# A change to a kernel

A Trainium2 kernel in raw Bass. Each change is traced through the code before it is run; then its result is given, and at the end why.

## The inputs

From the reference program:

~~~python
D_MODEL = 1024
BATCH = 1
SEQ = 256
DEPTH = 1
CTX_LEN = 256
GRID_W = 64
HEAD_DIM = 64
GQA_HEADS = 8
GQA_KV_HEADS = 2
GQA_GROUP = GQA_HEADS // GQA_KV_HEADS
DIFF_HEADS = 4
DIFF_V_DIM = 2 * HEAD_DIM
MIX_WIDTH = GQA_HEADS * HEAD_DIM + DIFF_HEADS * DIFF_V_DIM
A_Q_COLS = GQA_HEADS * HEAD_DIM
A_KV_COLS = GQA_KV_HEADS * HEAD_DIM
B_QK_COLS = DIFF_HEADS * 2 * HEAD_DIM
B_V_COLS = DIFF_HEADS * DIFF_V_DIM
QKV_COLS = A_Q_COLS + 2 * A_KV_COLS + 2 * B_QK_COLS + B_V_COLS
Q_BLOCK = 128
ROPE_THETA = 10000.0
N_EXPERTS = 32
TOP_K = 4
D_FF = D_MODEL
SWIGLU_ALPHA = 1.702
SWIGLU_LIMIT = 7.0
EXPERT_BLOCK = 128
N_MOD = 6
EPS = 1e-6
DEPTH_2 = 2
N_MIXERS = 2
N_RET = (DEPTH_2 + 1) // 2
N_S5 = DEPTH_2 // 2
RET_HEADS = 4
RET_DK = D_MODEL // RET_HEADS
RET_DV = 2 * RET_DK
RET_QK = RET_HEADS * RET_DK
RET_V = RET_HEADS * RET_DV
RET_PROJ = 2 * RET_QK + 2 * RET_V
RET_CHUNK = 128
ROPE_BASE = 10000.0
S5_GROUP = 16
S5_GROUPS = D_MODEL // S5_GROUP
S5_STATE = 64
def setup_inputs(seed=0):
    out = dict(first_inputs(seed))
    for name, value in second_inputs(seed + 1).items():
        if name != "x":
            out[name + "_2"] = value
    return out
def setup_inputs(seed=0):
    import zlib
    import numpy as np
    out = dict(_drawn_inputs(seed))
    spreads = {}
    factors = {'g_attn': 3.538,
     'gqa_q_norm': 8.0,
     'gqa_k_norm': 8.0,
     'b_router': 3.978,
     'b_in': 8.0,
     'b_out': 8.0,
     's5_lam_re_2': 64.0,
     's5_log_dt_2': 16.211,
     's5_b_re_2': 25.743,
     's5_b_im_2': 24.979,
     's5_c_re_2': 23.706,
     's5_c_im_2': 28.024,
     'ffn_conv_b_2': 5.172,
     'final_norm_g_2': 7.944,
     'diff_subln': 3.825,
     's5_lam_im_2': 5.839}
    for name, (base, spread) in spreads.items():
        noise = np.random.default_rng([zlib.crc32(name.encode()), seed]).standard_normal(out[name].shape)
        drawn = base * np.exp(spread * noise) if base else spread * noise
        out[name] = __import__('jax').numpy.asarray(drawn.astype(out[name].dtype))
    for name, factor in factors.items():
        out[name] = (out[name] * factor).astype(out[name].dtype)
    return out
~~~

## The kernel

This version passes the check below. Parts that the changes do not touch are left out, as marked.

~~~python
from contextlib import ExitStack
import numpy as np
import concourse.bass as bass
from concourse import mybir
F32 = mybir.dt.float32
I32 = mybir.dt.int32
U32 = mybir.dt.uint32
ALU = mybir.AluOpType
ACT = mybir.ActivationFunctionType
AX_X = mybir.AxisListType.X
P = 128
T = 256
TT = T // P
D = 1024
KD = D // P
# ... lines 16 to 35 left out
EARLY_ROUT = 2
# ... lines 37 to 55 left out
BANK = 512
# ... lines 57 to 82 left out
def constants():
# ... lines 84 to 107 left out
    put("fold", p[:, None] % CAP == np.arange(CAP)[None])
    half = P
    put("inv_freq", np.float32(10000.0) ** (-np.arange(half, dtype=np.float32) / half))
    put("in_mask", np.stack([(p // GROUP) % 2 == g for g in range(2)], 1))
    put("state_mask", np.stack([p // STATE == g for g in range(2)], 1))
    put("eps", np.full((P, 1), EPS))
    lag = t[None, None, :] - (p[:, None, None] + P * np.arange(2)[None, :, None])
    decay = np.zeros((P, RET_HEADS, 2, T))
    for h in range(RET_HEADS):
        log_gamma = np.log1p(-2.0 ** (-5.0 - h))
        decay[:, h] = np.where(lag >= 0, np.exp(log_gamma * np.maximum(lag, 0)), 0.0) / 16.0
    put("decay", decay)
# ... lines 120 to 138 stand in the diff
    steps = [("rs", 0)]
    for h in range(RET_HEADS):
        steps += [("ada2", 1, 4 + h), ("ro", h, 0), ("ro", h, 1)]
        if h < RET_HEADS - 1:
            steps += [("rs", h + 1), ("rvar", h)]
    return steps + [("cols", 7), ("rout", 0), ("rvar", RET_HEADS - 1), ("rout", 1)]
RET_STEPS = retention_steps()
def plan():
    chunks, slabs, bank, use = {}, {}, {}, {}
    uses = [0] * 4
    turn = {"among": (0, 1, 2, 3), "next": 0}
    def take_turns(*banks):
        turn.update(among=banks, next=0)
    def chunk(*keys):
        for k in keys:
            assert k not in chunks
            chunks[k] = len(chunks)
            b = turn["among"][turn["next"] % len(turn["among"])]
            bank[k], use[k] = b, uses[b]
            uses[b] += 1
            turn["next"] += 1
    def slab(key, n):
        for i in range(n):
            chunk((key, i))
        slabs[key] = len(chunks)
    chunk(("norm", 1))
    for key in MOD_KEYS[:4]:
        slab(key, 0)
    chunk(("cols", 0))
    chunk(("qa", 0), ("norm", 0), ("qa", 1))
    slabs["qa"] = len(chunks)
    slab("kva", 2)
    for key in SUMMED[:2]:
        slab(key, 0)
    slab("qb", 2)
    for key in SUMMED[2:5]:
        slab(key, 0)
    slab("kb", 4)
    for key in SUMMED[5:]:
        slab(key, 0)
    for t in range(KEY_TILES):
        chunk(("vb", t), *(("rope", i) for i in ROPES_AFTER[t]))
    slabs["vb"] = len(chunks)
    rope_uses = list(uses)
    take_turns(2, 3)
    ended = [2]
    for t in range(STEPS):
        for group in ended:
            chunk(("cols", group))
# ... lines 188 to 201 stand in the diff
        slab(key, 0)
    slab(("rq", 0), 2)
    chunk(("cols", 6))
    slab(("rq", 1), 2)
    for s in range(2):
        slab(("rk", s), 2)
    for s in range(4):
        slab(("rv", s), 2)
    for s in range(4):
        slab(("rg", s), 2)
    for step in RET_STEPS:
        if step[0] == "rout":
            continue
        if step[0] == "ada2":
            slab(step, 0)
        else:
            chunk(step)
    for s in range(4):
        slab(("rout", s), 0 if s < EARLY_ROUT else 1)
    def ffn(layer):
        if layer == 0:
            slab(MOD_KEYS[32], 0)
        chunk(("norm", 5 + 2 * layer))
        if layer == 0:
            for key in MOD_KEYS[33:]:
                slab(key, 0)
        for s in range(11):
            slab(("up", layer, s), 2)
            if layer == 0 and s == 0:
                chunk(("cols", 8))
        for s in range(8):
            slab(("down", layer, s), 1)
    ffn(0)
    chunk(("norm", 6))
    for s in range(2):
        slab(("s5in", s), 2)
    chunk(*(("s5y", part) for part in range(S5_PARTS)))
    for s in range(4):
        slab(("glu", s), 2)
    ffn(1)
    chunk(("norm", 8))
# ... lines 243 to 259 left out
    for key in SLAB_KEYS[SLABS_1:]:
# ... lines 261 to 280 left out
def transformer_blocks_kernel(nc, small, const, xT, cT, pos, w_ada, w_qkv, w_o, w_router, w_in,
# ... lines 282 to 284 left out
    with ctx:
# ... lines 286 to 296 left out
        mod2 = sb("mod2", [P, 2, 48])
        aff = sb("aff", [P, 8, KD])
# ... lines 299 to 303 left out
        psum = ctx.enter_context(nc.psum_tensor("psum", [P, 8, BANK], F32))
# ... lines 305 to 337 left out
        mix = h_all[:, :, 0:T]
# ... lines 339 to 455 left out
        acc_ready = sem("acc_ready")
# ... lines 457 to 462 left out
        affine_ready = sem("affine_ready")
# ... lines 464 to 478 left out
        probs_ready = sem("probs_ready")
# ... lines 480 to 562 left out
        def cols(w, n0, n1):
            return w[:, n0:n1].rearrange("(k p) n -> p k n", p=P)
        def source(key):
            kind, s = (key, 0) if isinstance(key, str) else (key[0], key[-1])
            if kind == "ada":
                return cols(w_ada, BANK * s, BANK * s + BANK)
            if kind == "ada2":
                return cols(w_ada2[key[1]], BANK * s, BANK * s + BANK)
            if kind in QKV_COLS:
                return cols(w_qkv, *QKV_COLS[kind])
            if kind in ("wo0", "wo1"):
                n = int(kind[2])
                return cols(w_o, BANK * n, BANK * n + BANK)
            if kind in ("rq", "rk", "rv", "rg"):
                n = {"rq": 0, "rk": 2, "rv": 4, "rg": 8}[kind] + s
                return cols(w_ret, BANK * n, BANK * n + BANK)
            if kind == "rout":
                return w_rout[s]
            if kind == "up":
                return cols(w_up[key[1]], BANK * s, BANK * s + BANK)
            if kind == "down":
                return w_down[key[1], s]
            if kind == "s5in":
                return cols(w_s5in, BANK * s, BANK * s + BANK)
            assert kind == "glu"
            return cols(w_glu, BANK * s, BANK * s + BANK)
# ... lines 589 to 595 left out
        def slab(key):
            return in_ring(SLOT[key], source(key))
# ... lines 598 to 609 left out
        def copied(eng, key):
            eng.wait_ge(acc_free[BANK_OF[key]], USE[key] + 1)
        EARLY_KEYS = [("rout", s) for s in range(EARLY_ROUT)]
        def slab_left(eng, key):
            if key in SUMMED:
                eng.wait_ge(mod_summed, SUMMED.index(key) + 1)
            elif key in MOD_NUMBER:
                eng.wait_ge(rows_used, MOD_NUMBER[key] + 1)
            elif key in EARLY_KEYS:
# ... lines 619 to 622 left out
        for t in range(STEPS):
# ... lines 624 to 634 left out
        NORMS = {
# ... lines 636 to 638 left out
            3: (x, h2, 3, mod2[:, 0, 0:8]),
            5: (x, h2, 4, mod2[:, 0, 24:32]),
            6: (x, h2, 5, mod2[:, 1, 0:8]),
            7: (x, h2, 6, mod2[:, 1, 24:32]),
# ... lines 643 to 658 left out
        def rows_copy(group):
            return max(group, 1)
        def rows_of(group):
            return rows[:, (group + 1) % 2, :] if group < 6 else turned_rows[group - 6]
        block = ctx.enter_context(nc.Block())
        @block.sync
        def _(sp):
# ... lines 666 to 677 left out
            for n, key in enumerate(SLAB_KEYS[:SLABS_1]):
                if n >= RING:
                    slab_left(sp, SLAB_KEYS[n - RING])
                load(n, source(key))
                if n == 4:
                    sp.dma_start(ctx_x, cT.rearrange("(k p) t -> p k t", p=P)).then_inc(ctx_in, 16)
                if n == 5:
                    sp.dma_start(smalls[:, SMALL_FIRST:], small[:, SMALL_FIRST:]).then_inc(small_rest_in, 16)
                if n == 11:
                    sp.dma_start(consts[:, CONST_FIRST:at_decay], const[:, CONST_FIRST:at_decay]
                                 ).then_inc(const_rest_in, 16)
                if n == 17:
# ... lines 690 to 696 stand in the diff
                    read_ready(sp, ("htok", 3))
                    for kk, out in enumerate(early_w[1]):
                        sp.dma_start(out, expert_source(1, 1)[:, kk, :]).then_inc(early_in[1], 16)
                if q < RING:
                    slab_left(sp, SLAB_KEYS[SLABS_1 + q - RING])
                else:
                    sp.wait_ge(moe.rows_done, 1 if q < 8 else 3)
                load(SLABS_1 + q, expert_source(j % 2, j // 2))
            with sp.Fori(1, PAIRS) as i:
                for j in range(12):
                    if j < 2:
                        sp.wait_ge(moe.product_ready, i * 6 - 2)
                    elif j < 4:
                        sp.wait_ge(moe.rows_done, i * 4)
                    elif j < 6:
# ... lines 712 to 717 left out
            def last_pair_left(j):
                if j < 2:
                    sp.wait_ge(moe.product_ready, 6 * PAIRS - 2)
                elif j < 4:
# ... lines 722 to 737 left out
            for n, key in enumerate(SLAB_KEYS[SLABS_1:]):
# ... lines 739 to 741 left out
                elif isinstance(FREED[key], int):
# ... lines 743 to 752 left out
        def _(pe):
# ... lines 754 to 764 left out
            def features(key, rhs, per_chunk, k_tiles=KD, m_tiles=4, first=None, within=None):
                arrived(key)
                w = slab(key)
# ... lines 768 to 783 left out
            def tokens(key, lhs, n_tok, width, at=0, first_chunk=0):
                w = slab(key)
# ... lines 786 to 791 left out
            def norm(i):
                begin(("norm", i))
                for k in range(KD):
                    pe.wait_ge(squares_ready, squares(i, k))
                    ins = nc.tensor.matmul(half(("norm", i), 0), con("ones"), sq[:, k, :],
# ... lines 797 to 800 left out
            def modulation_rows(key):
                group, s = MOD_NUMBER[key] // 4, MOD_NUMBER[key] % 4
                b = ROWS_BANK[group]
                arrived(key)
                w = slab(key)
                for k in range(KD):
                    q = k % 4
                    at = cond32[:, k, 6 - 2 * s:38 - 2 * s] if key[0] == "ada" else cond32_2[:, k, 3 - s:35 - s]
                    ins = nc.tensor.matmul(psum[32 * q:32 * q + 32, b, :], at, w[:, k, :],
                                           start=(s == 0 and k < 4), stop=(s == 3 and k >= 4))
                ins.then_inc(rows_used, 1)
            def summed_rows():
                pe.wait_ge(mod_summed, len(SUMMED))
                for n in range(len(SUMMED)):
                    q = n % 4
                    nc.tensor.matmul(psum[32 * q:32 * q + 32, ROWS_BANK[2], :], unit[:, 7 - n:39 - n],
                                     mod_sums[n // 4][:, n % 4, :], start=(n < 4), stop=(n >= 4)
                                     ).then_inc(rows_used, 1)
            def modulation_cols(group):
                key = ("cols", group)
                begin(key)
                pe.wait_ge(rows_copied, rows_copy(group))
                for m in range(4):
                    ins = nc.tensor.matmul(bank(key)[:, 8 * m:8 * m + 8], rows_of(group)[:, m * P:m * P + P],
                                           con("pick"), start=True, stop=True)
                end(ins)
            pe.wait_ge(const_in, 16)
            norm(1)
            pe.wait_ge(cond_ready, 2)
            for key in MOD_KEYS[:4]:
                modulation_rows(key)
            modulation_cols(0)
            features("qa", lambda k: h_all[:, k, T:N_KEYS], 2, first=h_tiles(1), within=lambda: norm(0))
            pe.wait_ge(h_ready, 16)
            arrived("kva")
            w = slab("kva")
# ... lines 837 to 856 left out
            w = slab("vb")
            for t in range(KEY_TILES):
# ... lines 859 to 865 left out
                for i in ROPES_AFTER[t]:
                    begin(("rope", i))
                    if i in (0, 1, 4):
                        pe.wait_ge(q_normed, 3)
                    elif i < 4:
                        copied(pe, ("qb", i - 2))
                    else:
                        copied(pe, ("kb", i - 5))
                    src = flat(q_all[:, 2 * i:2 * i + 2, :]) if i < 4 else k_all[:, i - 4, T:N_KEYS]
                    end(nc.tensor.matmul(bank(("rope", i))[:, 0:src.shape[-1]], con("rope_perm"), src,
                                         start=True, stop=True))
# ... lines 877 to 890 stand in the diff
            def turn(n, maps):
                pe.wait_ge(scaled_ready, maps[-1] + 1)
                if n >= 2:
                    pe.wait_ge(pt_ready, n - 1)
                elif n == 1:
                    pe.wait_ge(rows_copied, rows_copy(2))
                for kt in range(KEY_TILES):
                    ins = nc.tensor.transpose(psum[:, 6 + n % 2, kt * P:kt * P + P],
                                              probs[:, maps[0] % 4, kt * P:kt * P + P], con("ident"))
                ins.then_inc(pt_written, 1)
            def values_a(i):
                key = ("oa", i)
                begin(key)
                pe.wait_ge(pt_ready, 4 * i + 4)
                if i == 0:
                    copied(pe, ("kva", 1))
                for kt in range(KEY_TILES):
                    for a in range(2):
                        ins = nc.tensor.matmul(half(key, 0)[a * HD:a * HD + HD], v_all[:, kt, a * HD:a * HD + HD],
                                               turned_at(2 * i, a)[:, kt, :],
                                               start=(kt == 0), stop=(kt == KEY_TILES - 1))
                end(ins)
            def values_b(j):
                key = ("ob", j)
                begin(key)
                pe.wait_ge(pt_ready, 18 + 2 * j)
                if j == 0:
                    for i in range(4):
                        copied(pe, ("vb", i))
                for kt in range(KEY_TILES):
                    ins = nc.tensor.matmul(half(key, 0), v_all[:, kt, P * (j + 1):P * (j + 1) + P],
                                           turned_at(8 + 2 * j, 0)[:, kt, :],
                                           start=(kt == 0), stop=(kt == KEY_TILES - 1))
                end(ins)
            scores(0)
# ... lines 926 to 947 stand in the diff
                if k0 == 0 and m % 2 == 0:
                    begin(key)
                for k in range(k0, k1):
                    ins = nc.tensor.matmul(half(key, m % 2), wo[n][:, k, m * P:m * P + P], mix[:, k, :],
                                           start=(k == 0 and m % 2 == 0), stop=(k == KD - 1 and m % 2 == 1))
                if k1 == KD and m % 2:
                    end(ins)
            arrived("wo0")
            for i in range(4):
                copied(pe, ("oa", i))
            for m in range(4):
                wo_tile(0, m, 0, 4)
            for i in range(2):
                pe.wait_ge(qk_square, 3 + i)
                nc.tensor.matmul(psum[:, 4 + i, :], con("ones"), flat(sq[:, 2 * i:2 * i + 2, :]),
                                 start=True, stop=True).then_inc(onorm_ready, 1)
# ... lines 964 to 974 stand in the diff
                for k in range(KD):
                    if t == 0:
                        pe.wait_ge(h_ready, H_BASE[2] + k + 1)
                    ins = nc.tensor.matmul(bank(("router", 0))[:, t * E:t * E + E],
                                           h_moe[:, k, t * P:t * P + P], w_rt[:, k, :],
                                           start=(k == 0), stop=(k == KD - 1))
            end(ins)
            for c in range(4):
                begin(("htok", c))
                for m in range(4):
                    k = 4 * (c % 2) + m
                    ins = nc.tensor.transpose(bank(("htok", c))[:, m * P:m * P + P],
                                              h_moe[:, k, (c // 2) * P:(c // 2) * P + P], con("ident"))
                end(ins)
            begin(("pos", 0))
            pe.wait_ge(mask_ready, 1)
            b = bank(("pos", 0))
            nc.tensor.matmul(b[:, 0:E], con("before"), mask[:, 0, :], start=True, stop=True)
            nc.tensor.matmul(b[:, E:2 * E], con("ones"), mask[:, 0, :], start=True, stop=False)
            nc.tensor.matmul(b[:, E:2 * E], con("before"), mask[:, 1, :], start=False, stop=True)
            nc.tensor.matmul(b[:, 2 * E:3 * E], con("ones"), mask[:, 0, :], start=True, stop=False)
            end(nc.tensor.matmul(b[:, 2 * E:3 * E], con("ones"), mask[:, 1, :], start=False, stop=True))
            begin(("gates", 0))
            pe.wait_ge(mask_ready, 2)
            for t in range(TT):
                ins = nc.tensor.matmul(bank(("gates", 0))[0:E, t * P:t * P + P], gate[:, t, :],
                                       con("ident"), start=True, stop=True)
            end(ins)
# ... lines 1003 to 1008 stand in the diff
                for c in range(2):
                    for m in range(4):
                        k = 4 * c + m
                        for t in range(TT):
                            ins = nc.tensor.matmul(psum[:, c, m * P:m * P + width],
                                                   h_tok[:, t, k * P:k * P + P], sel[:, t, 0:width],
                                                   start=(t == 0), stop=(t == TT - 1))
                    ins.then_inc(s.gather_ready, 1)
            def scatter(s, at, free_at):
                for c in range(4):
                    pe.wait_ge(s.x_free[c % 2], free_at + c // 2)
# ... lines 1020 to 1081 left out
            copied(pe, ("gates", 0))
# ... lines 1083 to 1086 left out
                    ins.then_inc(bout_ready, 1)
            def tile_in_ring(j, k_tiles, kk):
                return in_rows(slot_at(MOE_0 + j), k_tiles)[:, kk, :]
            def first_full(j):
                if j in (2, 3):
                    pe.wait_ge(early_in[j - 2], 16 * (j - 1))
                else:
                    n = SLABS_1 + j if j < 2 else MOE_0 + j
                    pe.wait_ge(ring_full[slot_at(n)], 16 * (n // RING + 1))
            def first_tile(j, k_tiles, kk):
                if j == 2:
                    return early_w[0][:, kk, :]
                if j == 3:
                    return early_w[1][kk]
                return in_rows(slot_at(SLABS_1 + j if j < 2 else MOE_0 + j), k_tiles)[:, kk, :]
            experts(moe, 2, 0, first_full, first_tile)
            with pe.Fori(1, PAIRS) as i:
                def full(j):
                    n = MOE_0 + j
                    pe.wait_ge(ring_full[slot_at(n)], i * 32 + 16 * (n // RING + 1))
                experts(moe, 2, i, full, tile_in_ring)
            pe.wait_ge(over_ready, 1)
            n_jobs = pe.value_load(jobs[0:1, MAX_JOBS + 2:MAX_JOBS + 3], min_val=0, max_val=MAX_JOBS)
            with pe.If(n_jobs > 0):
                with pe.Fori(0, n_jobs) as i:
                    experts(moe, 1, i + PAIRS, lambda j: pe.wait_ge(again_full[j], i * 16 + 16), tile_in_ring)
            last_scatter(moe, n_jobs + PAIRS)
            begin(("norm", 3))
            for k in range(KD):
                pe.wait_ge(squares_ready, squares(3, k))
                nc.tensor.matmul(half(("norm", 3), 0), con("ones"), sq[:, k, :], start=(k == 0), stop=(k == KD - 1))
# ... lines 1118 to 1120 left out
            for key in MOD_KEYS[24:28]:
                modulation_rows(key)
            features(("rq", 0), lambda k: h2[:, k, :], 2, first=h_tiles(3))
            modulation_cols(6)
# ... lines 1125 to 1133 left out
            def rout_tiles(s, k0, k1):
                w = slab(("rout", s))
# ... lines 1136 to 1140 left out
            for step in RET_STEPS:
# ... lines 1142 to 1147 left out
                if kind == "ada2":
                    modulation_rows(step)
                    continue
                if kind == "cols":
                    modulation_cols(step[1])
# ... lines 1153 to 1159 left out
                elif kind == "ro":
# ... lines 1161 to 1209 left out
            def ffn(layer):
                if layer == 0:
                    pe.wait_ge(rout_added, 1)
                    modulation_rows(MOD_KEYS[32])
                norm(5 + 2 * layer)
                if layer == 0:
                    turn_b()
                    for key in MOD_KEYS[33:]:
                        modulation_rows(key)
                for s in range(11):
                    features(("up", layer, s), lambda k: h2[:, k, :], 2,
                             first=h_tiles(5 + 2 * layer) if s == 0 else None)
                    if layer == 0 and s == 0:
                        modulation_cols(8)
# ... lines 1224 to 1229 left out
            norm(6)
            sum_k()
            def chunk_inputs(part):
                copied(pe, (("s5in", part // 2), part % 2))
# ... lines 1234 to 1261 left out
            def s5_features(s, c, first=None):
                key = ("s5in", s)
                begin((key, c))
                for m in range(2):
                    for k in range(KD):
# ... lines 1267 to 1269 left out
                        ins = nc.tensor.matmul(half((key, c), m), slab(key)[:, k, at:at + P], h2[:, k, :],
# ... lines 1271 to 1285 left out
            def glu_part(keys, part):
                for key in keys:
# ... lines 1288 to 1290 left out
                    for k in (2 * part, 2 * part + 1):
                        for m in range(2):
                            at = P * (2 * c + m)
                            ins = nc.tensor.matmul(half(key, m), slab(("glu", s))[:, k, at:at + P], y5[:, k, :],
# ... lines 1295 to 1308 left out
            norm(8)
        @block.scalar
        def _(act):
            own = Steps(act, act_step)
            def norm(i):
# ... lines 1314 to 1316 left out
                elif i == 0:
                    act.wait_ge(ctx_in, 16)
                    read_ready(act, ("norm", 1))
# ... lines 1320 to 1322 left out
                for n in range(4):
                    if i == 3:
                        act.wait_ge(x_moe, n + 1)
                    for key in NORM_AFTER[i][n] if i in NORM_AFTER else []:
                        copied(act, key)
# ... lines 1328 to 1342 left out
            def apply(i):
                guess(("norm", i), rstd[:, 0, :], T, D, guess_ready)
                scale_and_shift(i)
            def scale_and_shift(i):
# ... lines 1347 to 1354 left out
                act.wait_ge(affine_ready, AFFINE[i])
                for k in range(KD):
                    act.wait_ge(normed_ready, 4 * norm_turn(i) + k // 2 + 1)
                    nc.scalar.activation(out[:, k, :], out[:, k, :], ACT.Identity,
                                         scale=aff[:, row, k:k + 1], bias=shift[:, k:k + 1]
                                         ).then_inc(h_ready, 1)
            def copy_rows(group):
                if group == 2:
                    act.wait_ge(q_normed, 3)
                elif group == 3:
                    act.wait_ge(q_ready, 9)
                elif group < 6 and group:
                    read_ready(act, ("cols", group - 2))
                act.wait_ge(rows_used, 4 * group + 4)
                nc.scalar.activation(rows_of(group), psum[:, ROWS_BANK[group], :], ACT.Copy).then_inc(rows_copied, 1)
# ... lines 1370 to 1376 left out
            norm(1)
            guess(("norm", 1), rstd[:, 0, :], T, D, guess_ready)
            copy_rows(0)
            scale_and_shift(1)
            norm(0)
            act.wait_ge(normed_ready, 4)
            guess(("norm", 0), rstd[:, 0, :], T, D, guess_ready)
# ... lines 1384 to 1386 left out
            def copy(key, out, width=BANK, scale=1.0):
                read_ready(act, key)
                src = bank(key)[:, 0:width]
                if len(out.shape) == 3:
                    src = src.rearrange("p (a b) -> p a b", b=out.shape[2])
                read_done(nc.scalar.activation(out, src, ACT.Copy, scale=scale), key)
            copy(("qa", 0), q_all[:, 0:2, :])
            copy(("qa", 1), q_all[:, 2:4, :])
            copy(("kva", 0), k_all[:, 0, :])
            for key in (("qa", 0), ("qa", 1), ("kva", 0)):
                copied(act, key)
            nc.scalar.activation(sq[:, 0:4, :], q_all[:, 0:4, :], ACT.Square).then_inc(qk_square, 1)
            nc.scalar.activation(flat(sq[:, 4:6, :]), k_all[:, 0, :], ACT.Square).then_inc(qk_square, 1)
            copy(("kva", 1), v_all[:, :, 0:P])
            copy(("qb", 0), q_all[:, 4:6, :])
            copy(("qb", 1), q_all[:, 6:8, :])
            for i in range(4):
                copy(("kb", i), k_all[:, 1 + i, :])
            act.wait_ge(qknorm_ready, 3)
            guesses([(y, psum[:, 4 + i, :]) for i, y in enumerate(QK_RSTD)], HD, qk_guess)
            for i in range(4):
                if i == 3:
                    copy_rows(2)
                copy(("vb", i), v_all[:, i, P:P + BANK])
            def probabilities(u):
# ... lines 1412 to 1414 left out
                nc.scalar.activation(probs[:, u % 4, :], psum[:, 4 + u % 2, :], ACT.Exp,
                                     bias=soft[:, u, 0:1], scale=ATT_SCALE, accum_out=soft[:, u, 1:2]
                                     ).then_inc(probs_ready, 1)
            def copy_turned(t, a):
                n = turns_of(t)[a][0]
                act.wait_ge(pt_written, n + 1)
                if t % 2 == 0:
                    if 4 <= t < 8:
                        read_ready(act, ("oa", t // 2 - 2))
                    elif t >= 8:
                        read_ready(act, ("oa", 2 if t < 12 else 3))
                b = t % 2
# ... lines 1427 to 1437 stand in the diff
                copy_values(t)
                for a in range(2):
                    if t + 1 < STEPS:
                        probabilities(2 * t + 2 + a)
                    if a < len(turns_of(t)):
# ... lines 1443 to 1449 stand in the diff
                nc.scalar.activation(sq[:, 2 * i:2 * i + 2, :], mix[:, 4 + 2 * i:6 + 2 * i, :], ACT.Square
                                     ).then_inc(qk_square, 1)
            act.wait_ge(onorm_ready, 2)
# ... lines 1453 to 1458 stand in the diff
                copy(("htok", c), h_tok[:, c // 2, BANK * (c % 2):BANK * (c % 2) + BANK])
            read_ready(act, ("gates", 0))
            read_done(nc.scalar.activation(gates_t[0:E, :], bank(("gates", 0))[0:E, 0:T], ACT.Copy), ("gates", 0))
            def copy_bank(s, out, src, signal):
                nc.scalar.activation(out, src, ACT.Copy).then_inc(signal, 1)
            def gathered(s, halves, base):
                width = CAP * halves
                for c in range(2):
                    act.wait_ge(s.gather_ready, base + (c + 1))
                    copy_bank(s, x_e[:, 4 * c:4 * c + 4, 0:width],
                              psum[:, c, :].rearrange("p (a b) -> p a b", b=P)[:, :, 0:width], s.x_copied)
            def experts(s, halves, i):
# ... lines 1471 to 1492 left out
            norm(3)
# ... lines 1494 to 1498 left out
            copy_rows(6)
# ... lines 1500 to 1502 left out
            for s in range(4):
                for t in range(TT):
# ... lines 1505 to 1508 left out
                    copied(act, key)
# ... lines 1510 to 1516 left out
                elif s == 1:
                    act.wait_ge(s5_dt, 2)
                    nc.scalar.activation(s5[:, 1, :], s5[:, 1, :], ACT.Exp).then_inc(s5_exp, 1)
                elif s == 2:
# ... lines 1521 to 1535 left out
            for step in RET_STEPS:
                kind, h = step[0], step[1]
                if kind == "ada2":
                    for group in groups_ending([step]):
                        copy_rows(group)
                elif kind == "ro":
# ... lines 1542 to 1550 left out
                    copy(step, ro_of[h % 2][:, 2 * c:2 * c + 2, :])
                elif kind == "rvar":
# ... lines 1553 to 1569 left out
            def ffn(layer):
                norm(5 + 2 * layer)
                apply(5 + 2 * layer)
                if layer == 0:
# ... lines 1574 to 1577 left out
                    copy_rows(8)
                w = sml("conv_w").rearrange("p (l c k) -> p l c k", l=2, c=3)[:, layer]
                b = sml("conv_b").rearrange("p (l k) -> p l k", l=2)[:, layer]
                for s in range(11):
                    for c in range(2):
                        n = 2 * s + c
                        key = (("up", layer, s), c)
                        if n < 11:
                            copy(key, val[:, 2 * n:2 * n + 2, :])
# ... lines 1587 to 1612 left out
            norm(6)
# ... lines 1614 to 1650 left out
            for s in range(2):
                for c in range(2):
                    copy((("glu", s), c), gl[:, 4 * s + 2 * c:4 * s + 2 * c + 2, :], scale=0.25)
# ... lines 1654 to 1661 left out
            norm(8)
            apply(8)
        @block.vector
        def _(dve):
# ... lines 1666 to 1674 left out
            def norm(i):
                src, out, row, _ = NORMS[i]
                key = ("norm", i)
                read_ready(dve, key)
                read_done(refine(half(key, 0), rstd[:, 0, :], rstd[:, 1, :], rstd[:, 2, :], D, guess_ready, norm_turn(i) + 1), key)
                copied(dve, key)
# ... lines 1681 to 1692 left out
            def modulation(group):
                key = ("cols", group)
                read_ready(dve, key)
                at = 16 * (group % 3)
                if group == 2:
                    src = bank(key)[:, 0:32].rearrange("p (m n) -> p n m", n=8)
                    out = mod[:, 16:48, 0].rearrange("p (n m) -> p n m", m=4)
                    b = sml("b_ada")[:, 16:48].rearrange("p (n m) -> p n m", m=4)
                    ins = V.tensor_tensor(out, src, b, ALU.add)
                elif group == 0:
                    src = bank(key)[:, 0:32].rearrange("p (m s c) -> p s m c", s=4, c=2)
                    out = mod[:, at:at + 16, :].rearrange("p (s m) c -> p s m c", m=4)
                    b = sml("b_ada")[:, at:at + 16].rearrange("p (s m) -> p s m", m=4)
                    ins = V.tensor_tensor(out, src, b.unsqueeze(3).to_broadcast([P, 4, 4, 2]), ALU.add)
                else:
                    layer = group // 3 - 1
                    src = bank(key)[:, 0:32].rearrange("p (m n) -> p n m", n=8)[:, 0:4, :]
                    out = mod2[:, layer, at:at + 16].rearrange("p (s m) -> p s m", m=4)
                    b = sml("b_ada2")[:, 48 * layer + at:48 * layer + at + 16].rearrange("p (s m) -> p s m", m=4)
                    ins = V.tensor_tensor(out, src, b, ALU.add)
                read_done(ins, key)
            dve.wait_ge(const_in, 16)
            norm(1)
            modulation(0)
            copied(dve, ("cols", 0))
            dve.wait_ge(dve_step, own.n)
            own.mark(V.scalar_tensor_tensor(out=aff[:, 0, :], in0=mod[:, 8:16, 1], scalar=1.0, in1=sml("g_attn"),
                                            op0=ALU.add, op1=ALU.mult))
            V.scalar_tensor_tensor(out=aff[:, 1, :], in0=mod[:, 8:16, 0], scalar=1.0, in1=sml("g_attn"),
                                   op0=ALU.add, op1=ALU.mult).then_inc(affine_ready, 1)
            norm(0)
# ... lines 1724 to 1732 left out
            for n, key in enumerate(SUMMED):
                dve.wait_ge(ring_full[SLOT[key]], FULL[key])
                w, out = slab(key), mod_sums[n // 4][:, n % 4, :]
# ... lines 1736 to 1753 left out
            for n_done, i in enumerate(i for after in ROPES_AFTER for i in after):
# ... lines 1755 to 1767 left out
                copied(dve, key)
# ... lines 1769 to 1774 left out
            def factor(u):
                dve.wait_ge(probs_ready, u + 1)
# ... lines 1777 to 1786 left out
            maximum(0)
            maximum(1)
            factor(0)
            factor(1)
            ended = [2]
            for t in range(STEPS):
                if t + 1 < STEPS:
                    for u in (2 * t + 2, 2 * t + 3):
                        maximum(u)
                    for u in (2 * t + 2, 2 * t + 3):
                        factor(u)
# ... lines 1798 to 1813 stand in the diff
                own.link(refine(psum[:, 4 + i, :], y, rope_t[:, 0, :], rope_t[:, 1, :], P, qk_guess, 4 + i))
                o = mix[:, 4 + 2 * i:6 + 2 * i, :]
                own.link(V.tensor_tensor(o, o, two(y), ALU.mult))
                ins = V.tensor_scalar(o, o, sml("g_sub"), 1.0 - LAMBDA_INIT, ALU.mult, ALU.mult)
                if i == 0:
                    own.link(ins)
                else:
                    ins.then_inc(mix_ready, 1)
                    dve.wait_ge(mix_ready, 1)
            def add_to_x(key, m0, gate_col, n=2, last=None):
                read_ready(dve, key)
# ... lines 1825 to 1831 left out
            def x_complete(keys):
                for key in keys:
                    copied(dve, key)
                V.memset(tiny[:, 499:500], 0.0).then_inc(x_ready, 1)
            keys = [("wo0", 0), ("wo0", 1), ("wo1", 0), ("wo1", 1)]
            for n, key in enumerate(keys):
                add_to_x(key, 2 * n, mod[:, 16:24, 0])
            dve.wait_ge(dve_step, own.n)
            x_complete(keys)
            norm(2)
            key = ("router", 0)
# ... lines 1843 to 1845 left out
            copied(dve, key)
# ... lines 1847 to 1867 left out
            key = ("pos", 0)
# ... lines 1869 to 1876 left out
            copied(dve, key)
# ... lines 1878 to 1932 left out
            def last_scattered(s, n):
# ... lines 1934 to 1939 left out
                for c in range(4):
                    dve.wait_ge(s.x_ready, n * 8 + (c + 1))
                    for m in range(2):
                        k = 2 * c + m
                        ins = V.scalar_tensor_tensor(out=x[:, k, :], in0=psum[:, 6 + c % 2, m * T:m * T + T],
                                                     scalar=mod[:, 40 + k, 0:1], in1=x[:, k, :],
                                                     op0=ALU.mult, op1=ALU.add)
                        if m == 0:
                            own.mark(ins)
                    ins.then_inc(s.x_free[c % 2], 1)
                    dve.wait_ge(s.x_free[c % 2], n * 4 + (2 + c // 2))
# ... lines 1951 to 1956 stand in the diff
                dve.sem_inc(moe.y_copied, 1)
            for c in range(4):
                dve.wait_ge(bout_ready, c + 1)
                V.tensor_copy(y_moe[:, 2 * c:2 * c + 2, :], two(psum[:, 4 + c, :])).then_inc(bout_read, 1)
            dve.wait_ge(bout_read, 4)
            for c in range(2):
                dve.sem_inc(moe.x_free[c], 1)
            experts(moe, 2, 0, (0, 1), 0, (2, 3), 0)
            for b in range(1, BLOCKS):
                own.mark(V.tensor_scalar(flags[:, b - 1, :], count, float(CAP * b), None, ALU.is_gt))
            dve.wait_ge(dve_step, own.n)
# ... lines 1968 to 1992 left out
            key = ("norm", 3)
# ... lines 1994 to 1997 left out
            copied(dve, key)
# ... lines 1999 to 2027 left out
            for n, (name, dst) in enumerate((("rq", rq), ("rk", rk))):
                for h in range(RET_HEADS):
# ... lines 2030 to 2035 left out
                    copied(dve, key)
# ... lines 2037 to 2040 left out
                    if n == 0 and h == 1:
                        modulation(6)
                        copied(dve, ("cols", 6))
                        V.tensor_scalar(aff[:, 5, :], mod2[:, 1, 8:16], 1.0, None, ALU.add).then_inc(affine_ready, 1)
# ... lines 2045 to 2084 left out
            for s in range(4):
                for c in range(2):
# ... lines 2087 to 2093 left out
                    copied(dve, key)
                    V.memset(tiny[:, 499:500], 0.0).then_inc(ret_gate, 1)
            dve.wait_ge(decay_in, 16)
            for step in RET_STEPS:
                kind, h = step[0], step[1]
                key = step
                if kind == "cols":
                    modulation(h)
                elif kind == "rs":
# ... lines 2103 to 2109 left out
                    copied(dve, key)
                    dve.wait_ge(dve_step, own.n)
                    dve.sem_inc(ret_s, 1)
                elif kind == "rvar":
# ... lines 2114 to 2116 left out
                    copied(dve, key)
                    o = ro_of[h % 2]
                    copied(dve, ("ro", h, 0))
                    copied(dve, ("ro", h, 1))
# ... lines 2121 to 2125 left out
            for s in range(EARLY_ROUT):
                dve.wait_ge(rout_ready, s + 1)
                for m in range(2):
                    k = 2 * s + m
                    ins = V.scalar_tensor_tensor(out=x[:, k, :], in0=psum[:, 6 + s, T * m:T * m + T],
                                                 scalar=mod2[:, 0, 16 + k:17 + k], in1=x[:, k, :],
# ... lines 2132 to 2135 left out
            keys = [(("rout", s), 0) for s in range(EARLY_ROUT, 4)]
            for s, key in enumerate(keys):
                add_to_x(key, 2 * (EARLY_ROUT + s), mod2[:, 0, 16:24])
            dve.wait_ge(dve_step, own.n)
            dve.wait_ge(rout_added, EARLY_ROUT)
            x_complete(keys)
            def ffn(layer):
                norm(5 + 2 * layer)
                if layer == 0:
                    modulation(8)
                    copied(dve, ("cols", 8))
                    V.tensor_scalar(aff[:, 6, :], mod2[:, 1, 32:40], 1.0, None, ALU.add).then_inc(affine_ready, 1)
                w = sml("conv_w").rearrange("p (l c k) -> p l c k", l=2, c=3)[:, layer]
                for m in range(11):
# ... lines 2150 to 2167 left out
                    copied(dve, key)
# ... lines 2169 to 2172 left out
                keys = [(("down", layer, s), 0) for s in range(8)]
                for s, key in enumerate(keys):
                    add_to_x(key, s, mod2[:, layer, 40:48], n=1)
                x_complete(keys)
            def finish(layer, m):
# ... lines 2178 to 2181 left out
                copied(dve, (("up", layer, n // 2), n % 2))
# ... lines 2183 to 2187 left out
            norm(6)
# ... lines 2189 to 2223 left out
            def gelu_out(part):
# ... lines 2225 to 2229 left out
                copied(dve, key)
# ... lines 2231 to 2253 left out
            for n in range(4):
                dve.wait_ge(glu_tanh, n + 1)
                key = (("glu", n // 2), n % 2)
                copied(dve, key)
# ... lines 2258 to 2260 left out
                for m in range(2):
                    k = 2 * n + m
                    ins = V.scalar_tensor_tensor(out=x[:, k, :], in0=gl[:, k, :], scalar=mod2[:, 1, 16 + k:17 + k],
# ... lines 2264 to 2271 left out
            norm(8)
        @block.gpsimd
        def _(pool):
# ... lines 2275 to 2281 left out
            pool.dma_start(rot[:, 0, 0:T].bitcast(I32), pos).then_inc(pos_in, 16)
# ... lines 2283 to 2309 left out
            for n in range(2):
                if n == 1:
                    pool.wait_ge(rows_used, len(MOD_KEYS))
# ... lines 2313 to 2375 left out
            read_ready(pool, ("norm", 6))
# ... lines 2377 to 2387 left out
def kernel(**inputs):
# ... lines 2389 to 2424 left out
    arrays = {
        "small": small, "const": constants(),
        "xT": a["x"][0].T, "cT": a["ctx"][0].T,
        "pos": np.broadcast_to(a["pos_2"], (P, T)),
# ... lines 2429 to 2446 left out
~~~

## The check

Each version is built for the chip and then run in the instruction-level simulator with its race detector on. The run must end, and the outputs must be finite and agree with the reference within bounds. A version can fail by a data race, a semaphore race, a deadlock, NaN or inf, wrong values, a read of memory that it has not written, or a refusal by the build. The simulator fills memory that was never written with NaN and refuses most reads of bytes that still belong to an earlier tile.

## Change 1, to the kernel above

~~~diff
--- before.py
+++ after.py
@@ -120,19 +120,22 @@
     return c
 ROPES_AFTER = [(2, 3), (5, 6, 7), (8, 0, 4, 1), ()]
 STEPS = 16
-STEP_SLABS = [1, 1, 1, 0] * 4
+STEP_SLABS = [1, 1] + [0, 1] * 6 + [0, 0]
 MOD_KEYS = ([("ada", s) for s in range(12)] + [("ada2", 0, s) for s in range(12)]
             + [("ada2", 1, s) for s in range(12)])
 MOD_NUMBER = {key: n for n, key in enumerate(MOD_KEYS)}
 MOD_GROUPS = len(MOD_KEYS) // 4
-ROWS_BANK = [4, None, 7, 0, 1, 0, 5, 4, 6]
+ROWS_BANK = [4, None, 7, 0, 1, 7, 5, 4, 6]
+GAP_KEYS = MOD_KEYS[20:24]
 SUMMED = MOD_KEYS[4:12]
 def attention_slabs():
-    keys = iter(MOD_KEYS[12:24])
+    keys = iter(MOD_KEYS[12:20])
     steps = [[next(keys) for _ in range(n)] for n in STEP_SLABS]
     assert next(keys, None) is None
     return steps
 ATT_SLABS = attention_slabs()
+def values_of(i):
+    return ("oa", i) if i < 4 else ("ob", i - 4)
 def groups_ending(keys):
     return [MOD_NUMBER[key] // 4 for key in keys if MOD_NUMBER[key] % 4 == 3]
 def retention_steps():
@@ -188,14 +191,20 @@
         for key in ATT_SLABS[t]:
             slab(key, 0)
         ended = groups_ending(ATT_SLABS[t])
-        if t % 2:
-            chunk(("oa", t // 2) if t < 8 else ("ob", (t - 8) // 2))
-    chunk(*(("cols", group) for group in ended))
+        if t % 2 == 0 and t:
+            chunk(values_of(t // 2 - 1))
+    chunk(values_of(STEPS // 2 - 1))
     take_turns(0, 1, 2, 3)
+    for key in GAP_KEYS[:2]:
+        slab(key, 0)
     slab("wo0", 2)
     slab("wo1", 2)
-    chunk(("norm", 2), ("router", 0), ("htok", 0), ("htok", 1), ("htok", 2), ("htok", 3), ("pos", 0),
-          ("gates", 0))
+    for key in GAP_KEYS[2:]:
+        slab(key, 0)
+    chunk(("norm", 2), ("router", 0), ("htok", 0), ("htok", 1), ("htok", 2), ("htok", 3))
+    take_turns(2, 3)
+    chunk(("pos", 0), ("gates", 0), ("cols", 5))
+    take_turns(0, 1, 2, 3)
     before_loop = len(slabs)
     chunk(("norm", 3))
     for key in MOD_KEYS[24:28]:
@@ -690,7 +699,7 @@
                     sp.dma_start(consts[:, at_decay:], const[:, at_decay:]).then_inc(decay_in, 16)
             for q in range(12 - EARLY_SLABS):
                 j = q if q < 2 else q + EARLY_SLABS
-                if q == 4:
+                if q == 0:
                     read_ready(sp, ("ob", 3))
                     sp.dma_start(early_w[0], expert_source(0, 1)).then_inc(early_in[0], 16)
                 if q == RING:
@@ -877,14 +886,14 @@
             def scores(t):
                 if t == 0:
                     pe.wait_ge(q_ready, 8)
-                else:
-                    pe.wait_ge(probs_ready, 2 * t)
                 if t == 4:
                     pe.wait_ge(q_ready, 9)
                     for i in range(4):
                         copied(pe, ("kb", i))
                 for u in (2 * t, 2 * t + 1):
                     tile, part, kt, b = MAPS[u]
+                    if t:
+                        pe.wait_ge(probs_ready, u - 1)
                     nc.tensor.matmul(psum[:, 4 + u % 2, :], q_all[part:part + HD, tile, b * P:b * P + P],
                                      k_all[part:part + HD, kt, :], start=True, stop=True
                                      ).then_inc(scores_ready, 1)
@@ -926,22 +935,29 @@
             for b in range(2):
                 pe.wait_ge(acc_free[b], ROPE_USES[b])
             ended = [2]
+            def modulations(t, ended):
+                for group in ended:
+                    modulation_cols(group)
+                for key in ATT_SLABS[t]:
+                    modulation_rows(key)
+                return groups_ending(ATT_SLABS[t])
+            def values(i):
+                if i < 4:
+                    values_a(i)
+                else:
+                    values_b(i - 4)
             for t in range(STEPS):
+                if t == 0:
+                    ended = modulations(t, ended)
                 if t + 1 < STEPS:
                     scores(t + 1)
                 for n, maps in turns_of(t):
                     turn(n, maps)
-                for group in ended:
-                    modulation_cols(group)
-                for key in ATT_SLABS[t]:
-                    modulation_rows(key)
-                ended = groups_ending(ATT_SLABS[t])
-                if t % 2 and t < 8:
-                    values_a(t // 2)
-                elif t % 2:
-                    values_b((t - 8) // 2)
-            for group in ended:
-                modulation_cols(group)
+                if t:
+                    ended = modulations(t, ended)
+                if t % 2 == 0 and t:
+                    values(t // 2 - 1)
+            values(STEPS // 2 - 1)
             wo = [slab(("wo0", "wo1")[n]) for n in range(2)]
             def wo_tile(n, m, k0, k1):
                 key = (("wo0", "wo1")[n], m // 2)
@@ -964,11 +980,15 @@
             arrived("wo1")
             for m in range(4):
                 wo_tile(1, m, 0, 4)
+            for key in GAP_KEYS[:2]:
+                modulation_rows(key)
             pe.wait_ge(mix_ready, 1)
             for n in range(2):
                 for m in range(4):
                     wo_tile(n, m, 4, KD)
             norm(2)
+            for key in GAP_KEYS[2:]:
+                modulation_rows(key)
             begin(("router", 0))
             pe.wait_ge(router_in, 16)
             for t in range(TT):
@@ -1003,6 +1023,7 @@
             for c in range(4):
                 copied(pe, ("htok", c))
             copied(pe, ("pos", 0))
+            modulation_cols(5)
             def gather(s, halves, n):
                 width = CAP * halves
                 pe.wait_ge(s.sel_ready, n)
@@ -1427,11 +1448,9 @@
                 src = psum[:, 6 + n % 2, :].rearrange("p (k t) -> p k t", t=P)
                 nc.scalar.activation(turned_at(t, a)[:, :, b * P:b * P + P], src, ACT.Copy).then_inc(pt_ready, 1)
             def copy_values(t):
-                if t % 2 == 0 and 2 <= t <= 8:
-                    copy(("oa", t // 2 - 1), mix[:, t // 2 - 1, :], T)
-                elif t % 2 == 0 and t > 8:
-                    j = (t - 10) // 2
-                    copy(("ob", j), mix[:, 4 + j, :], T)
+                if t % 2 and t > 1:
+                    i = (t - 3) // 2
+                    copy(values_of(i), mix[:, i, :], T)
             probabilities(0)
             probabilities(1)
             for t in range(STEPS):
@@ -1443,7 +1462,7 @@
                         copy_turned(t, a)
                 for group in groups_ending(ATT_SLABS[t]):
                     copy_rows(group)
-            copy_values(STEPS)
+            copy_values(STEPS + 1)
             for i in range(2):
                 for j in range(2):
                     copied(act, ("ob", 2 * i + j))
@@ -1453,6 +1472,7 @@
             guesses([(y, psum[:, 4 + i, :]) for i, y in enumerate(QK_RSTD[:2])], P, qk_guess)
             norm(2)
             apply(2)
+            copy_rows(5)
             act.wait_ge(top_ready, 1)
             nc.scalar.activation(top_e[:, :, 0:TOP_K], top_e[:, :, 0:TOP_K], ACT.Exp).then_inc(top_exp, 1)
             for c in range(4):
@@ -1798,16 +1818,13 @@
                 for group in ended:
                     modulation(group)
                 ended = groups_ending(ATT_SLABS[t])
-            for group in ended:
-                modulation(group)
-            for group in range(2, 6):
+            for group in range(2, 5):
                 copied(dve, ("cols", group))
             V.scalar_tensor_tensor(out=aff[:, 2, :], in0=mod[:, 32:40, 0], scalar=1.0, in1=sml("g_ffn"),
                                    op0=ALU.add, op1=ALU.mult).then_inc(affine_ready, 1)
             own.mark(V.tensor_tensor(g_square, sml("g_final"), sml("g_final"), ALU.mult))
             own.mark(V.scalar_tensor_tensor(out=aff[:, 3, :], in0=mod2[:, 0, 8:16], scalar=1.0, in1=sml("g_final"),
                                             op0=ALU.add, op1=ALU.mult))
-            V.tensor_scalar(aff[:, 4, :], mod2[:, 0, 32:40], 1.0, None, ALU.add).then_inc(affine_ready, 1)
             for i in range(2):
                 y = QK_RSTD[i]
                 dve.wait_ge(onorm_ready, i + 1)
@@ -1951,6 +1968,9 @@
                     dve.wait_ge(dve_step, own.n)
                     dve.sem_inc(x_moe, 1)
             select(moe, 2, (0, 1), 0)
+            modulation(5)
+            copied(dve, ("cols", 5))
+            V.tensor_scalar(aff[:, 4, :], mod2[:, 0, 32:40], 1.0, None, ALU.add).then_inc(affine_ready, 1)
             own.link(V.memset(y_slot, 0.0))
             own.link(V.memset(g_slot, 0.0))
             for c in range(2):
~~~

### Trace

1. Hunks in order.
- Constants: `STEP_SLABS` becomes `[1, 1] + [0, 1] * 6 + [0, 0]`; `ROWS_BANK[5]` goes 0 to 7; `GAP_KEYS` = `MOD_KEYS[20:24]`; `values_of` is new.
- `plan`: values chunks move to even t > 0 with one trailing; `GAP_KEYS` slabs go around wo0/wo1; pos, gates and cols 5 take banks 2, 3, 2.
- SP: the `early_w[0]` load moves from q 4 to q 0.
- PE `scores`: per-map wait `probs_ready, u - 1`, banks 4/5.
- PE loop: modulations and values are reordered.
- PE: gap rows go to bank 7 around norm(2); `modulation_cols(5)` comes before `gather`.
- ACT: `copy_values` at odd t; `copy_values(STEPS + 1)`; `copy_rows(5)` after `apply(2)`.
- DVE: `range(2, 5)`; `modulation(5)` and the `aff[:, 4, :]` write move behind `select`.

2. Slab steps. The list has 2 + 12 + 2 = 16 entries and sums to 8. Keys 12, 13 go to t = 0, 1; keys 14 to 19 to t = 3, 5, 7, 9, 11, 13. Group 3 ends at t = 5 and group 4 at t = 13. Nothing is pending after t = 15, so dropping the trailing `for group in ended` on PE, DVE and in `plan` loses no group.

3. `acc_ready` is one semaphore, so does the chunk order match PE's `end` order? Plan: cols 2; oa0 (t = 2); oa1 (t = 4); cols 3, oa2 (t = 6); oa3 (t = 8); ob0 (t = 10); ob1 (t = 12); cols 4, ob2 (t = 14); ob3. PE runs `modulations(t, ended)` before `values(t // 2 - 1)`, and t = 0 only moves ahead of `scores(1)`. Then come wo0, wo1, norm 2, router, htok 0 to 3, pos, gates, cols 5. PE ends its `wo_tile` pairs in that order, and its `modulation_cols(5)` follows gates. The orders are equal.

4. Banks from `take_turns(2, 3)`: cols 2 has 2, oa0 3, oa1 2, cols 3 3, oa2 2, oa3 3, ob0 2, ob1 3, cols 4 2, ob2 3, ob3 2. Could a `begin` wait for a reader that waits for PE? oa2 at t = 6 needs oa1 copied; ACT copies i = (5-3)//2 = 1 at t = 5. cols 3 at t = 6 needs oa0, copied at ACT t = 3. oa3 needs DVE's modulation(3), run in DVE step 6. ob2 at t = 14 needs ob1, copied at ACT t = 13 from PE t = 12. ob3 needs DVE's modulation(4) in step 14. Each reader depends on earlier PE work, so no cycle appears.

5. Turned buffers. `values_a(i)` waits `pt_ready, 4 * i + 4`, which is steps 2i and 2i+1 copied. PE t = 2 waits for 4, supplied by ACT steps 0 and 1. ACT `copy_turned(4, ·)` reads `("oa", 0)` ready, issued at PE t = 2; t = 6 waits for oa1 (PE t = 4); t = 8 for oa2 (PE t = 6); t = 12 for oa3 (PE t = 8). `values_b(3)` waits for 24, and the total of turns is 16 + 8 = 24. Overwrites remain guarded by the `read_ready` lines and nothing waits on itself.

6. `scores`: u = 2 waits `probs_ready` 1, so Exp of map 0 has finished with bank 4. u = 3 waits 2, bank 5. u = 31 waits 30, map 29, bank 5. DVE's maximum of the same bank feeds Exp's `bias=soft[:, u, 0:1]`; the wait inside `probabilities` is left out. PE-against-ACT collision on a bank is closed by that count. `probs[:, u % 4, :]` reuse is ordered by ACT's earlier `copy_turned` waiting `pt_written`, as ACT step t writes maps 2t+2 and 2t+3 after the turns of step t-1.

7. `copy_values`: t = 3, 5, ..., 15 give i = 0 to 6, and 17 gives 7. `mix[:, i, :]` for i = 4 to 7 equals the old `4 + j`. ACT writes all eight feature tiles once, before the `copied(act, ("ob", ...))` waits; PE's `copied(pe, ("oa", i))` covers tiles 0 to 3.

8. Row banks. Groups 3 and 4 hold banks 0 and 1 through attention, which no attention chunk uses. PE's `modulation_cols(4)` waits `rows_copied` 4 before wo0 opens bank 0. Group 5 in bank 7: the last turns used 6 and 7, and ACT has finished with both at `pt_ready` 24, which `values(7)` waits for. wo, norm and router use banks 0 to 3 and onorm 4 and 5, so the open accumulation between the two halves of `GAP_KEYS` is not cleared: the Trainium skill's PSUM page limits a starting matmul's clearing to its own bank and quadrants. Later, the bias products read at `psum[:, 4 + c, :]` use bank 7; PE passes `modulation_cols(5)`, hence `rows_copied` 5, before them.

9. Row counts: 4 + 8 + 8 + 4 = 24 = `4 * 5 + 4`. `copy_rows` is called for 0, 2, 3, 4, 5, so `rows_copied` is 5 there, as `rows_copy(5)` asks, and 6 for group 6. `rows_of(5)` is rows[0], last used for modulation rows by cols 3; `copy_rows(5)` waits for `("cols", 3)`. `copy_rows(4)` waits for cols 2, its own slot's last reader.

10. Deadlock around norm 2: ACT finishes `apply(2)`, then needs the gap rows; PE issues the last two of them after norm(2) and before the router, with no ACT result between. Their slabs precede the expert slabs on SP, so the moved `read_ready(sp, ("ob", 3))` at q = 0 cannot hold them back. ob3 needs only slabs already queued. The same ob3 wait still guards `early_w[0]`.

11. `affine_ready`: increments are now aff 1, aff 2, then aff 4 later. `AFFINE` is left out. If norm 2 asked for 3, ACT would hang; but row 2's own increment is number 2, and row 4 serves norm 5. Row 3 is marked, with later `dve_step` waits before the third increment. `modulation(5)` writes `mod2[:, 0, 32:48]`, and `copied(dve, ("cols", 5))` orders the aff read. ffn(0) is its first user.

12. Bank 2 after cols 5: PE waits `copied(pe, ("pos", 0))` before it, but not for DVE's read of cols 5. `gather` writes only banks 0 and 1, bias products 4 to 7, scatter 6 and 7. Some expert product uses bank 2 or 3. DVE reads cols 5 after `select` but before `dve.sem_inc(moe.y_copied, 1)` and the `bout_ready` reads. If bank 2 holds y output, y_copied gates it. If it holds the first up-product, only an unseen wait orders it. The expert body is left out, so this stays open. An overlap would raise a collision, which the Trainium skill's PSUM page says the hardware does not arbitrate.

13. Weighing: chunk order, banks, counts and buffers all agree on the printed lines. The riskiest access is PE's next write to bank 2 after cols 5, closed as far as visible by `copied(dve, ("cols", 5))` standing ahead of the `y_copied` increments. The forecast is a pass, with a bank 2 race as the main alternative and the unseen `AFFINE` table behind it.

Verdict before the run: it passes the check (chance of passing: 71 in 100).

### Result

The version failed with a data race.

~~~text
PsumBankConflict: PSUM bank conflict (core 0): PE WRITE(psum) and the earlier DVE READ(psum) both use PSUM bank 2, partitions 0-31, and nothing orders them: the earlier instruction is DVE instruction #332 and engine PE is only synchronized with DVE instructions through #331.
Prior Instruction I-6368 : DVE TensorTensor wait:S[acc_ready]>=50 out=[dt.float32@mod2_set+32:[[96, 128], [1, 16]]] in=[dt.float32@psum_set+1024:[[4096, 128], [1, 4], [8, 4]], dt.float32@smalls_set+643:[[1283, 128], [1, 16]]] op=AluOpType.add  update:S[acc_free2]++1
Current Instruction I-1427 :  PE Matmult out=[dt.float32@psum_set+1024:[[4096, 64], [1, 512]]] in=[dt.float32@ring_set+13312:[[24576, 128], [1, 512]], dt.float32@arena_set+6144:[[17040, 128], [1, 64]]] start_tensor_calc=True stop_tensor_calc=False tile_size=(128, 64) tile_position=(0, 0) 
~~~

## Trying a fix

Step 12 names this open order: DVE instruction #332 is `modulation(5)` reading bank 2 at `acc_ready` 50, and PE matmul I-1427 writes bank 2 knowing DVE only through #331. PE needs `acc_free2` for cols 5; one wait after gates precedes every expert product and follows the issue of cols 5.

~~~diff
--- before.py
+++ after.py
@@ -1102,4 +1102,5 @@
             pe.wait_ge(bout_in, 16)
             copied(pe, ("gates", 0))
+            copied(pe, ("cols", 5))
             for k in range(KD):
                 ins = nc.tensor.matmul(psum[:, 4 + k // 2, T * (k % 2):T * (k % 2) + T],
~~~

The DVE read itself increments `acc_free2`, so the new wait orders it before all later PE writes to bank 2. DVE reaches `modulation(5)` before its `bout_ready` waits, and `select` has no printed need of later PE work, so a deadlock is unlikely. Later chunks in bank 2 already wait through `begin`. The remaining risk is a second fault behind this one, in the left-out `AFFINE` table or expert body. Chance of passing: 85 in 100.

The patched version passed the check.

The run confirms that the PE wait closes the reported conflict and that no other fault shows in this check; the patched version was not run on a chip. The patch cures the fault. It also holds the bias products, which write banks 4 to 7, behind DVE's `modulation(5)`, giving up that overlap. The same wait directly before `experts(moe, 2, 0, first_full, first_tile)` would leave them free.

## Why change 1 failed

The deciding rule comes from the Trainium skill's PSUM page: two engines that use one bank and quadrant must be ordered by a semaphore. In the kernel before the change, cols 5 was read before norm 2, and PE's later waits covered that read.

A chip has the same missing order: an overlap raises `PSUM_COLLISION`, or the starting product overwrites unread columns and spoils `mod2`. How often that would happen was not measured.

The trace in hindsight. Step 12 reached the right bank and pair, and noted that PE does not wait for DVE's read of cols 5. It left the matter open, and step 13 called the access closed, as far as visible, by `copied(dve, ("cols", 5))`. A wait on DVE's queue does not make PE wait. The `y_copied` increments cover only PE work that waits for them, and the first product in the bank need not.

The printed code showed the gap. Ahead of the experts PE has `copied(pe, ("htok", c))`, `copied(pe, ("pos", 0))` and `copied(pe, ("gates", 0))`, explicit waits for the readers of earlier chunks. The new chunk, last user of bank 2 before the experts, had none. Nor can the `sel_ready` wait be counted on, since `modulation(5)` stands after `select(moe, 2, (0, 1), 0)`.

The bank assignments of step 4 and the row counts of step 9 hold.

To carry over. When a new chunk becomes the last user of a PSUM bank before code that writes banks outside the chunk plan, look for a wait on the writing engine that covers the read: for the reader's own increment, for a later one on a compute instruction of the same engine, or through another engine that has waited for it. The reader's own wait does not order the writer.
